# A change to a kernel

A Trainium2 kernel in raw Bass. Each change is traced through the code before it is run; then its result is given, and at the end why.

## The inputs

From the reference program:

~~~python
D_MODEL = 1024
BATCH = 1
SEQ = 512
DEPTH = 1
D_MIX = D_MODEL
RWKV_WIDTH = D_MIX // 2
RWKV_HEAD_DIM = 64
RWKV_HEADS = RWKV_WIDTH // RWKV_HEAD_DIM
DECAY_LORA = 64
ICLR_LORA = 64
GATE_LORA = 128
GLA_V_WIDTH = D_MIX - RWKV_WIDTH
GLA_HEADS = 4
GLA_DV = GLA_V_WIDTH // GLA_HEADS
GLA_DK = GLA_DV // 2
GLA_K_WIDTH = GLA_HEADS * GLA_DK
GLA_GATE_LORA = 16
GLA_TAU = 16.0
GLA_CHUNK = 16
N_GROUPS = 4
EXPERTS_PER_GROUP = 8
N_EXPERTS = N_GROUPS * EXPERTS_PER_GROUP
TOP_K = 2
D_EXPERT = 512
MOE_BLOCK = 128
RMS_EPS = 1e-6
RWKV_GN_EPS = 64e-5
RWKV_SPLITS = (RWKV_WIDTH, RWKV_WIDTH, RWKV_WIDTH, DECAY_LORA, DECAY_LORA, ICLR_LORA, ICLR_LORA, GATE_LORA)
GLA_SPLITS = (GLA_K_WIDTH, GLA_K_WIDTH, GLA_V_WIDTH, GLA_GATE_LORA, GLA_GATE_LORA, GLA_V_WIDTH)
RWKV_COLS = sum(RWKV_SPLITS)
D_IN_PROJ = RWKV_COLS + sum(GLA_SPLITS)
DEPTH_2 = 2
GRID_W = 64
CTX_LEN = 256
N_EVEN = (DEPTH_2 + 1) // 2
N_ODD = DEPTH_2 // 2
RNN_WIDTH = D_MODEL // 2
LRU_HEADS = 8
LRU_C = 8.0
def setup_inputs(seed=0):
    out = dict(first_inputs(seed))
    for name, value in second_inputs(seed + 1).items():
        if name != "x":
            out[name + "_2"] = value
    return out
def setup_inputs(seed=0):
    import zlib
    import numpy as np
    out = dict(_drawn_inputs(seed))
    spreads = {}
    factors = {'rw_a0_f': 2.746,
     'rw_a0_b': 2.721,
     'rw_ln_b': 4.363,
     'moe_b_coarse': 6.249,
     'moe_b_fine': 4.809,
     'conv_a_b_2': 3.578,
     'lru_br_2': 64.0,
     'lru_bi_2': 40.948,
     'conv_b_b_2': 8.0,
     'filt_freq_2': 2.812,
     'cf_b1_2': 8.0,
     'cf_dw_b_2': 8.0,
     'cf_ln_g_2': 2.759,
     'cf_ln_b_2': 32.71,
     'cf_b2_2': 24.053,
     'rw_w2_f': 3.108,
     'rw_w2_b': 2.674,
     'norm2_g_2': 2.678}
    for name, (base, spread) in spreads.items():
        noise = np.random.default_rng([zlib.crc32(name.encode()), seed]).standard_normal(out[name].shape)
        drawn = base * np.exp(spread * noise) if base else spread * noise
        out[name] = jnp.asarray(drawn.astype(out[name].dtype))
    for name, factor in factors.items():
        out[name] = (out[name] * factor).astype(out[name].dtype)
    return out
~~~

## The kernel

This version passes the check below. Parts that the changes do not touch are left out, as marked.

~~~python
import math
from contextlib import ExitStack
import numpy as np
import concourse.bass as bass
from concourse import mybir
ALU = mybir.AluOpType
ACT = mybir.ActivationFunctionType
F32 = mybir.dt.float32
F32R = mybir.dt.float32r
I32 = mybir.dt.int32
U32 = mybir.dt.uint32
AX = mybir.AxisListType
P = 128
D = 1024
KD = D // P
T = 512
KT = T // P
RMS_EPS = 1e-6
RW = 512
CT = RW // P
# ... lines 21 to 29 left out
RW_CHUNK, RW_LEVELS = 64, 6
# ... lines 31 to 71 left out
        self.sem, self.n = sem, 0
    def up(self, by=1):
        self.n += by
        return self.sem, by
class Since:
    def __init__(self, counter, ahead=0):
        self.counter, self.base = counter, counter.n + ahead
    def up(self, by=1):
        return self.counter.up(by)
    def at(self, n):
        return self.counter.sem, self.base + n
# ... lines 83 to 96 left out
    def put(name, v, rows=P):
# ... lines 98 to 138 left out
    tok, to = row % RW_CHUNK, np.arange(RW_CHUNK)[None, :]
# ... lines 140 to 150 left out
    cols.add("reset", np.tile(np.arange(T) % RW_CHUNK != 0, (P, 1)))
# ... lines 152 to 166 left out
def build(nc, A, out, vec_at, const_at):
    ctx = ExitStack()
    with ctx:
# ... lines 170 to 172 left out
        def sbuf(stack, name, shape, dt=F32):
            names[name] = names.get(name, 0) + 1
            if names[name] > 1:
                name = f"{name}_{names[name]}"
            return stack.enter_context(nc.sbuf_tensor("s_" + name, shape, dt))
        def place(name, at, shape, dt=F32):
            names[name] = names.get(name, 0) + 1
            return nc.alloc_sbuf_tensor_at(f"s_{name}_{names[name]}", shape, dt, offset=at)
        ps = ctx.enter_context(nc.psum_tensor("ps", [P, 8, 512], F32))
# ... lines 182 to 187 left out
        ident, ones, head_ones, before, spread = (table(n, P) for n in ("ident", "ones", "head_ones", "before", "spread"))
        slots, experts, overflows = table("slots", SLOTS), table("experts", N_EXP1), table("overflows", N_OVER)
        first4, first8 = table("first4", 4), table("first8", 8)
        def vcol(name, k, n=1):
            at = vec_at[name] + k
            return vec[:, at:at + n]
        inputs_in = signal("inputs_in")
        mm_done = signal("mm_done")
# ... lines 196 to 199 left out
        dve_out = signal("dve_out")
        act_out = signal("act_out")
# ... lines 202 to 216 left out
        def vlink(ins):
            ins.then_inc(*dve_step.up())
            nc.vector.wait_ge(dve_step.sem, dve_step.n)
# ... lines 220 to 300 left out
        class Modulation:
# ... lines 302 to 325 left out
            def vector(self, dve, first, end):
                for u in range(first, min(end, len(self.jobs))):
                    l, m, which = self.jobs[u]
# ... lines 329 to 352 left out
        def project_first(W, rows, masks, masks_in, parts, proj, gla_q, gla_k, gla_v, gla_gl, gla_og, sums, back, reset, jobs):
            w, spans = w_first, first_spans
            def flat(t):
                return t.rearrange("p c n -> p (c n)")
# ... lines 357 to 370 left out
            ends = {max(i for i, t in enumerate(tiles) if t[0] == u): u for u in range(len(spans))}
            starts = {min(i for i, t in enumerate(tiles) if t[0] == u): u for u in range(len(spans))}
            with ExitStack() as st:
# ... lines 374 to 383 left out
                spare = [flat(proj[:, 2 * t:2 * t + 2, :]) for t in range(KT)]
                warmed, gl_split, squared, ms_done, root_done = (Since(x) for x in (norm_dst, norm_sums_here, norm_squared, norm_ms, norm_root))
                diag_done, turned, x_hi, x_lo = (Since(x) for x in (norm_diag, norm_spread, norm_hi, norm_lo))
                m0, a0, v0, p0 = mm_done.n, act_evac.n, dve_out.n, pool_out.n
# ... lines 388 to 393 left out
                with nc.Block() as block:
# ... lines 395 to 406 left out
                    def _(pool):
                        nc.gpsimd.memset(pad[:], 0.0).then_inc(*pool_out.up())
# ... lines 409 to 447 left out
                    def _(act):
# ... lines 449 to 453 left out
                        for t in range(2, KT):
                            nc.scalar.activation(spare[t], rows[:, t, :], ACT.Square, accum_out=total[:, t:t + 1]).then_inc(*squared.up())
                        act.wait_ge(*ms_done.at(1))
                        nc.scalar.activation(root[:], ms[:], ACT.Sqrt).then_inc(*root_done.up())
                        W.split_hi(act, 0)
                        act.wait_ge(inputs_in.sem, 32)
                        for k in range(KD):
                            act.wait_ge(*turned.at(k + 1))
                            nc.scalar.activation(parts[0][:, k, :], ps[:, k, :], ACT.Copy, scale=vcol("ln1_w", k)).then_inc(*x_hi.up())
                        W.split_hi(act, 1)
                        act.wait_ge(small_here.sem, 48)
                        nc.scalar.activation(gl_parts[0][:], w_gl[:], ACT.Copy).then_inc(*gl_split.up())
# ... lines 466 to 471 left out
                        for i, (u, j, kind, idx) in enumerate(tiles):
                            act.wait_ge(mm_done.sem, m0 + i + 1)
                            src = ps[:, i % 8, :]
                            if kind == "rwkv":
                                if idx >= 3:
                                    act.wait_ge(dve_out.sem, v0 + idx - 2)
                                ins = nc.scalar.activation(pad[:, idx % 3, 1:T + 1], src, ACT.Copy)
                            elif kind == "qk":
                                dst = gla_q if idx < 2 else gla_k
# ... lines 481 to 497 left out
                            if i == z_end:
                                act.wait_ge(act_evac.sem, a0 + i + 1)
                                alink(nc.scalar.activation(flat(back), flat(back), ACT.Exp, scale=-1.0))
                                nc.scalar.activation(flat(back), flat(back), ACT.Ln, bias=1.0).then_inc(gates.sem, 1)
# ... lines 502 to 505 left out
                    def _(dve):
# ... lines 507 to 512 left out
                        dve.wait_ge(*squared.at(2))
# ... lines 514 to 516 left out
                        dve.wait_ge(inputs_in.sem, 32)
                        V.tensor_tensor(diag[:], bcast(ident, KT), rstd[:].unsqueeze(2).to_broadcast([P, KT, P]), ALU.mult).then_inc(*diag_done.up())
                        W.split_lo_unit(dve, 0)
                        for k in range(KD):
                            dve.wait_ge(*x_hi.at(k + 1))
                            V.scalar_tensor_tensor(parts[1][:, k, :], ps[:, k, :], vcol("ln1_w", k), parts[0][:, k, :].bitcast(F32), ALU.mult, ALU.subtract).then_inc(*x_lo.up())
# ... lines 523 to 525 left out
                        V.tensor_tensor(gl_parts[1][:], w_gl[:], gl_parts[0][:].bitcast(F32), ALU.subtract).then_inc(*gl_split.up())
                        for i, (u, j, kind, idx) in enumerate(tiles):
                            if kind == "rwkv":
                                dve.wait_ge(act_evac.sem, a0 + i + 1)
                                p, dst = pad[:, idx % 3, 1:T + 1], proj[:, idx, :]
                                vlink(nc.vector.tensor_tensor(dst, pad[:, idx % 3, 0:T], pad[:, idx % 3, 2:T + 2], ALU.add))
                                vlink(nc.vector.scalar_tensor_tensor(dst, dst, 0.5, p, ALU.mult, ALU.subtract))
                                nc.vector.scalar_tensor_tensor(dst, dst, vcol("rw_mu", idx), p, ALU.mult, ALU.add).then_inc(*dve_out.up())
# ... lines 534 to 536 left out
                                dve.wait_ge(gates.sem, 1)
                                vlink(nc.vector.tensor_tensor(flat(back), flat(back), flat(sums), ALU.add))
                            if i in (z_end + 3, z_end + 4):
                                d = i - z_end - 3
                                way = slice(None, None, -1) if d else slice(None)
                                for c in range(2):
                                    ins = nc.vector.tensor_tensor_scan(sums[:, 2 * d + c, way], reset, back[:, 2 * d + c, way], 0.0, ALU.mult, ALU.add)
                                vlink(ins)
                            if i == z_end + 5:
                                blocks = [x.rearrange("p c (b i) -> p (c b) i", i=GLA_SUB) for x in (back, sums)]
                                mid = blocks[1][:, :, GLA_SUB // 2:GLA_SUB // 2 + 1]
                                nc.vector.tensor_tensor(blocks[0], blocks[1], mid.to_broadcast([P, 4 * T // GLA_SUB, GLA_SUB]), ALU.subtract)
# ... lines 549 to 595 stand in the diff
            v0 = dve_evac.n
            jobs = [(src, dst, n) for src, dst in pairs for n in range(src.shape[2] // P)]
            with nc.Block() as block:
                @block.tensor
                def _(pe):
                    for j, (src, dst, n) in enumerate(jobs):
                        if j >= 8:
                            if j % 2:
                                pe.wait_ge(act_evac.sem, a0 + (j - 8) // 2 + 1)
                            else:
                                pe.wait_ge(dve_evac.sem, v0 + (j - 8) // 2 + 1)
                        n_c = src.shape[1]
                        for c in range(n_c):
                            last = nc.tensor.transpose(ps[:, j % 8, c * P:(c + 1) * P], src[:, c, n * P:(n + 1) * P], ident)
                        last.then_inc(*mm_done.up())
                @block.scalar
                def _(act):
                    for j, (src, dst, n) in enumerate(jobs):
                        if j % 2:
                            act.wait_ge(mm_done.sem, m0 + j + 1)
                            nc.scalar.activation(dst[:, n, :], ps[:, j % 8, 0:src.shape[1] * P], ACT.Copy).then_inc(*act_evac.up())
                @block.vector
                def _(dve):
                    for j, (src, dst, n) in enumerate(jobs):
# ... lines 620 to 709 stand in the diff
            C, N_STEP, BLK, TOP = RW_CHUNK, T // RW_CHUNK, 2 * CT, RW_LEVELS - 1
            qt, rt, kt, bt, tot, v_back = (bufs[n] for n in ("q", "r", "k", "b", "tot", "v_back"))
            X2, Z2, N2, RB2, RK2, S2, vt2, diag2 = (bufs[n] for n in ("X", "Z", "N", "RB", "RK", "S", "v_tok", "diag"))
            U, BT, rhs, sa, b_tok, k_tok = (bufs[n] for n in ("U", "BT", "rhs", "sa", "b_tok", "k_tok"))
            same, strict, incl = masks["same64"], masks["strict64"], masks["incl64"]
            first, first_t = masks["level0"], masks["level0_t"]
            rows = (slice(0, C), slice(C, 2 * C))
            blocks = [(d, c) for d in range(2) for c in range(CT)]
            def level(l):
                return masks["levels"][:, (l - 1) * (C // 2):l * (C // 2)]
            def part(ap, l, which):
                return ap.rearrange("p h (m two b) -> p h m two b", two=2, b=2 ** l)[:, :, :, which, :]
# ... lines 722 to 758 left out
            with ExitStack() as st:
                pe_did, dve_did, act_did, pool_did = (signal("rw_" + n) for n in ("pe", "dve", "act", "pool"))
                later = Modulation(st, side, at=(SCAN_AT["mod_w"], SCAN_AT["mod_silu"]))
                with nc.Block() as block:
                    @block.sync
                    def _(sp):
                        later.load(sp)
# ... lines 766 to 892 left out
                    def _(dve):
                        tt, sided = nc.vector.tensor_tensor, 0
                        dve.wait_ge(pool_did.sem, 1)
                        for i, job in enumerate(jobs):
# ... lines 897 to 900 left out
                            X, Z, N, RB, RK = (x[j % 2] for x in (X2, Z2, N2, RB2, RK2))
# ... lines 902 to 935 left out
        def rwkv_output(proj, y, kd_sum, g2, ahead):
            v_ = proj[:, 8:12, :]
            with ExitStack() as st:
                sq = sbuf(st, "gn_sq", [P, CT, T])
                m0, v0, a0 = mm_done.n, dve_out.n, act_out.n
# ... lines 941 to 943 left out
                    def _(sp):
                        ahead.load(sp, 0, 2)
                    @block.gpsimd
                    def _(pool):
                        ahead.split_lo(pool, 0, 2)
                        ahead.early = True
# ... lines 950 to 967 left out
                    def _(act):
                        ahead.split_hi(act, 0)
                        ahead.split_hi(act, 1)
                        act.wait_ge(dve_out.sem, v0 + CT + 1)
                        nc.scalar.activation(sq[:, 0, :], sq[:, 0, :], ACT.Sqrt).then_inc(*act_out.up())
# ... lines 973 to 992 left out
        def gla_mixer(q, k, v, sums, back, og, o, both):
            NT, C, N, HALF = 2, GLA_CHUNK, GLA_N, GLA_SUB
            limit = math.exp(GLA_CLAMP)
            rows = (slice(0, 64), slice(64, 128))
            def flat(t):
                return t.rearrange("p c n -> p (c n)")
            def way(t, d):
                return t[:, d * NT:(d + 1) * NT, :]
            def chunks(t, d):
                return way(t, d).rearrange("p c (n i) -> p (c n) i", i=C)
            with ExitStack() as st:
                ek, eq, kc, qc = (sbuf(st, "g_" + n, [P, 2 * NT, T]) for n in ("ek", "eq", "kc", "qc"))
                ex = sbuf(st, "g_ex", [P, 2 * NT, N * HALF])
                keys = [sbuf(st, f"g_keys{d}", [P, NT, N, 2 * C]) for d in range(2)]
                last_decay = sbuf(st, "g_last", [P, 2 * NT, N])
                kt = sbuf(st, "g_kt", [P, 2, N, NT, C])
                att = sbuf(st, "g_att", [P, 2, N, NT, C])
                S = sbuf(st, "g_S", [P, 2, N, NT, P])
                sq = sbuf(st, "g_sq", [P, 4, 512])
                on = sbuf(st, "g_on", [P, N, NT, P])
                mean, root, scale = (sbuf(st, "g_" + n, [P, N * NT]) for n in ("mean", "root", "scale"))
                to_end, exped, scaled_k, kt_ps, kt_sb, att_ps, att_sb, u_ps, state, qc_sb = (signal("gla_" + n) for n in ("to_end", "exped", "scaled", "kt_ps", "kt_sb", "att_ps", "att_sb", "u_ps", "state", "qc_sb"))
                o_ps, squared, meaned, rooted, normed, turned = (signal("gla_" + n) for n in ("o_ps", "squared", "meaned", "rooted", "normed", "turned"))
# ... lines 1016 to 1140 left out
                            dve.wait_ge(exped.sem, EXP[(d, "ex")])
# ... lines 1142 to 1195 left out
        route_weights_here = signal("route_weights_here")
        route_zeroed = signal("route_zeroed")
        route_src_hi = signal("route_src_hi")
        route_src_lo = signal("route_src_lo")
        route_shift_done = signal("route_shift_done")
        route_x_based = signal("route_x_based")
        route_x_done = signal("route_x_done")
        route_xw_done = signal("route_xw_done")
        route_sq_done = signal("route_sq_done")
        route_total_done = signal("route_total_done")
        route_bias_here = signal("route_bias_here")
        route_scored = signal("route_scored")
        route_ms_done = signal("route_ms_done")
        route_root_done = signal("route_root_done")
        route_rstd_done = signal("route_rstd_done")
        route_lg_done = signal("route_lg_done")
        route_row_done = signal("route_row_done")
        route_row_out = signal("route_row_out")
        route_row_hi = signal("route_row_hi")
# ... lines 1215 to 1438 left out
                def _(sp):
                    R.sync_weights(sp, A["moe_w_route"], A["moe_b_route"], R.row_bias[0:1, :])
                    R.sync_ring(sp, load_ahead)
                @block.gpsimd
                def _(pool):
                    R.gpsimd(pool)
# ... lines 1445 to 1457 left out
                def _(act):
                    R.scalar_tiles(act)
                    act.wait_ge(dve_out.sem, v0 + 1)
                    nc.scalar.activation(t4[:], t4[:], ACT.Exp).then_inc(*act_out.up())
                    R.scalar_rows(act, 0, 3)
                    act.wait_ge(dve_out.sem, v0 + 2)
                    nc.scalar.activation(col["e2"][:], col["e2"][:], ACT.Exp).then_inc(*act_out.up())
                    R.scalar_rows(act, 3, 2 * KT)
# ... lines 1466 to 1549 left out
                def _(sp):
                    R.sync_weights(sp, A["router_2"][l], A["router_2"][l].rearrange("(p k) e -> p k e", p=P), w_dealt[:])
                    R.sync_ring(sp, load_ahead, True)
                @block.gpsimd
                def _(pool):
                    R.gpsimd(pool)
# ... lines 1556 to 1572 left out
                def _(act):
                    R.scalar_tiles(act)
                    act.wait_ge(dve_out.sem, v0 + 1)
                    nc.scalar.activation(lg[:], lg[:], ACT.Exp).then_inc(*act_out.up())
                    R.scalar_rows(act, 0, 2 * KT)
# ... lines 1578 to 1751 left out
                    def _(pool):
                        nc.gpsimd.memset(Y_hi[:].bitcast(F32), 0.0).then_inc(zeroed.sem, 1)
                        nc.gpsimd.memset(Y_lo[:].bitcast(F32), 0.0).then_inc(zeroed.sem, 1)
                        nc.gpsimd.memset(GT[:].bitcast(F32), 0.0).then_inc(zeroed.sem, 1)
# ... lines 1756 to 1953 left out
                    def _(pool):
                        nc.gpsimd.memset(hid[:], 0.0).then_inc(mm.sem, 1)
                        pool.wait_ge(mm.sem, 1)
                        nc.gpsimd.memset(G[:], 0.0).then_inc(dve_did.sem, 1)
# ... lines 1958 to 2006 left out
                    def _(act):
                        n = blocks(act)
                        with act.If(n > 0):
                            with act.Fori(0, N_OVER) as o:
                                with act.If(o < n):
                                    act.wait_ge(mm.sem, o * NP + p_at["gate"] + 1)
                                    act.wait_ge(dve_did.sem, o * NV + 1)
                                    nc.scalar.activation(hid[0:SLOTS, :], ps[0:SLOTS, 2, :], ACT.Silu).then_inc(silu.sem, 1)
# ... lines 2015 to 2119 left out
                    def _(sp):
                        M.load(sp)
# ... lines 2122 to 2281 left out
                        def scan(j):
                            way = slice(None, None, -1) if j >= CT else slice(None)
                            return V.tensor_tensor_scan(h[:, j, way], r[:, j, way], i_[:, j, way], 0.0, ALU.mult, ALU.add)
# ... lines 2285 to 2345 left out
        def lru_and_filters(xa, gates, rate, start, total, spec, Kc, Ks, at):
# ... lines 2347 to 2372 left out
            with nc.Block() as block:
                @block.sync
                def _(sp):
                    for dst, src in ((z[:], A["hy_z"]), (w1[:], A["filt_w1_2"]), (w2[:], A["filt_w2_2"])):
                        sp.dma_start(dst, src).then_inc(*hidden_in.up(16))
                    for dst, src in ((w3[:], A["filt_w3_2"]), (win[:], A["hy_window"].rearrange("(t p) c -> p t c", p=P)),
                                     (spec[:], A["hy_spectrum"].rearrange("(t p) f -> p t f", p=P))):
                        sp.dma_start(dst, src).then_inc(*tables_in.up(16))
# ... lines 2381 to 2444 left out
                def _(dve):
# ... lines 2446 to 2472 left out
                    def scan(j):
                        dve.wait_ge(pool_out.sem, p0 + j + 1)
                        dve.wait_ge(act_out.sem, a0 + 4 * n_j + j + 1)
                        vlink(V.tensor_tensor(i_[:, j, :], i_[:, j, :], th[:, j, :], ALU.mult))
                        way = slice(None, None, -1) if j >= CT else slice(None)
                        V.tensor_tensor_scan(h[:, j, way], r[:, j, way], i_[:, j, way], start[:, j:j + 1], ALU.mult, ALU.add).then_inc(*dve_out.up())
# ... lines 2479 to 2498 left out
                def _(pool):
                    for j in range(n_j):
                        pool.wait_ge(act_out.sem, a0 + n_j + j + 1)
                        nc.gpsimd.tensor_tensor(i_[:, j, :], i_[:, j, :], xa[:, j % CT, :], ALU.mult).then_inc(*pool_out.up())
                    for c in range(CT):
                        pool.wait_ge(dve_out.sem, v0 + n_j + CT + c + 1)
                        nc.gpsimd.tensor_tensor(h[:, CT + c, :], h[:, CT + c, :], h[:, c, :], ALU.add).then_inc(*pool_out.up())
                        pool.wait_ge(pool_out.sem, p0 + n_j + c + 1)
                        nc.gpsimd.tensor_tensor(total[:, c, :], total[:, c, :], h[:, CT + c, :], ALU.mult)
        def hyena_conv(o, z, to, gates, spec, inv, inv_here, Kc, Ks, ahead, at):
            with ExitStack() as st:
# ... lines 2510 to 2518 left out
                m0, a0, v0, e0 = mm_done.n, act_evac.n, dve_out.n, dve_evac.n
# ... lines 2520 to 2522 left out
                    def _(sp):
                        if not ahead.loaded:
                            sp.dma_start(inv[:], A["hy_inverse"].rearrange("(f p) t -> p f t", p=P)).then_inc(inv_here.sem, 16)
                            ahead.load(sp, 0, 2)
                            ahead.loaded = True
# ... lines 2528 to 2639 left out
        def conformer(W, u, acc, at, shift, ahead, loaded):
# ... lines 2641 to 2649 left out
            squared, in_dst, in_hi, in_lo = (Since(norm_squared), signal("cf_squared_odd")), Since(norm_dst), Since(norm_hi), Since(norm_lo)
            gated, mixed, meaned, centred, ln_squared, ln_scaled = (signal("cf_" + n) for n in ("gated", "mixed", "meaned", "centred", "squared", "scaled"))
            m0, a0, p0 = mm_done.n, act_out.n, pool_out.n
# ... lines 2653 to 2655 left out
            with nc.Block() as block:
                @block.sync
                def _(sp):
                    W.load(sp, loaded)
                    W.all_split(sp)
                    ahead.load(sp, 0, 2)
                @block.gpsimd
                def _(pool):
                    nc.gpsimd.memset(inverse[:], 1.0 / D).then_inc(*pool_out.up())
# ... lines 2665 to 2727 left out
                def _(dve):
# ... lines 2729 to 2745 left out
                    for m in range(KD):
                        dve.wait_ge(act_out.sem, a0 + m + 1)
                        V.scalar_tensor_tensor(u[:, m, :], bank(m, 0), vcol("cf_b1_2", m), sig[:, m % 2, :], ALU.add, ALU.mult).then_inc(gated.sem, 1)
                        W.split_lo_unit(dve, m + 2)
                        dve.wait_ge(gated.sem, m + 1)
# ... lines 2751 to 2759 left out
                    for c in range(KD):
                        V.tensor_tensor(acc[:, c, :], acc[:, c, :], ps[:, MEAN, :], ALU.subtract).then_inc(centred.sem, 1)
# ... lines 2762 to 2766 left out
                    for c in range(KD):
                        V.scalar_tensor_tensor(acc[:, c, :], acc[:, c, :], vcol("cf_ln_g_2", c), L.spread, ALU.mult, ALU.mult).then_inc(ln_scaled.sem, 1)
        def norm_and_store(gain, gain_here):
            with ExitStack() as st:
# ... lines 2771 to 2776 left out
                turned, summed, meaned, rooted, scaled_rows = signal("out_turned"), signal("out_summed"), signal("out_meaned"), signal("out_rooted"), signal("out_scaled")
                s0 = stored.n
                with nc.Block() as block:
                    @block.sync
                    def _(sp):
                        for t in range(KT):
                            sp.wait_ge(scaled_rows.sem, 2 * t + 2)
                            sp.dma_start(out[t * P:(t + 1) * P, :], rows[:, t, :]).then_inc(*stored.up(16))
                        sp.wait_ge(stored.sem, s0 + 16 * KT)
                    @block.tensor
                    def _(pe):
                        for t in range(KT):
                            for half in range(2):
                                for c in range(4):
                                    last = nc.tensor.transpose(ps[:, 2 * t + half, c * P:(c + 1) * P], xT[:, half * 4 + c, t * P:(t + 1) * P], ident)
                                last.then_inc(turned.sem, 1)
                    @block.scalar
                    def _(act):
                        for t in range(KT):
                            for half in range(2):
                                act.wait_ge(turned.sem, 2 * t + half + 1)
                                nc.scalar.activation(square[:, half, :], ps[:, 2 * t + half, :], ACT.Square, accum_out=part[:, t, half:half + 1]).then_inc(summed.sem, 1)
                            act.wait_ge(meaned.sem, t + 1)
                            nc.scalar.activation(root[:, t:t + 1], ms[:, t:t + 1], ACT.Sqrt).then_inc(rooted.sem, 1)
                    @block.vector
                    def _(dve):
                        V = nc.vector
                        dve.wait_ge(gain_here.sem, 16)
                        for t in range(KT):
                            at = slice(t, t + 1)
                            dve.wait_ge(summed.sem, 2 * t + 2)
                            vlink(V.tensor_tensor(ms[:, at], part[:, t, 0:1], part[:, t, 1:2], ALU.add))
                            V.tensor_scalar(ms[:, at], ms[:, at], 1.0 / D, RMS_EPS, ALU.mult, ALU.add).then_inc(meaned.sem, 1)
                            dve.wait_ge(rooted.sem, t + 1)
# ... lines 2811 to 2820 left out
        with ExitStack() as blk1:
            mix = sbuf(blk1, "mix", [P, 2 * CT, T])
            with ExitStack() as mixers:
# ... lines 2824 to 2827 left out
                masks = {n: mk[:, const_at[n] - first_mask:const_at[n] - first_mask + size] for n, size in sizes.items()}
                proj = sbuf(mixers, "proj", [P, 15, T])
                with ExitStack() as gla:
                    gla_q = sbuf(gla, "gla_q", [P, 2, T])
                    gla_k = sbuf(gla, "gla_k", [P, 2, T])
                    gla_v = sbuf(gla, "gla_v", [P, GLA_N, 2, P])
                    gla_gl = sbuf(gla, "gla_gl", [32, T])
                    gla_og = sbuf(gla, "gla_og", [P, CT, T])
                    with ExitStack() as first:
                        rows = mix[:].rearrange("p (t h) n -> p t (h n)", h=2)
                        parts = [sbuf(first, f"h_part{j}", [P, KD, T], F32R) for j in range(2)]
                        W = first_weights(first)
                        project_first(W, rows, mk, A["consts"][:, const_at["base_end"] + 1:], parts, proj, gla_q, gla_k, gla_v, gla_gl, gla_og, mix[:, 0:CT, :], mix[:, CT:2 * CT, :], masks["reset"], [(0, m, 0) for m in range(MOD_COLS)])
                    gla_mixer(gla_q, gla_k, gla_v, mix[:, 0:CT, :], mix[:, CT:2 * CT, :], gla_og, mix[:, CT:2 * CT, :], masks["both64"])
                with ExitStack() as rwkv:
                    w2 = sbuf(rwkv, "w2s", [P, RW])
                    a2 = sbuf(rwkv, "a2s", [P, RW])
# ... lines 2845 to 2856 stand in the diff
                        for n in ("X", "Z", "N", "RB", "RK", "v_tok"):
                            bufs[n] = [old.pop(), old.pop()]
                        for n in ("S", "diag"):
                            bufs[n] = [sbuf(scan, "rw_" + n, [P, 2 * CT, RW_CHUNK]) for _ in range(2)]
                        bufs["U"] = {l: sbuf(scan, "rw_U", [P, 2 * CT, RW_CHUNK]) for l in range(1, RW_LEVELS)}
                        for n in ("BT", "rhs", "sa", "b_tok", "k_tok"):
                            bufs[n] = sbuf(scan, "rw_" + n, [P, 2 * CT, RW_CHUNK])
                        rwkv_scan(bufs, proj[:, 8:12, :], mix[:, 0:CT, :], masks, [(0, m, 1) for m in range(16)] + [(1, m, 0) for m in range(MOD_SCAN)])
                    W = square_weights(FIRST_W_AT, A["w_out"])
                    rwkv_output(proj, mix[:, 0:CT, :], kd_sum, g2, W)
            with ExitStack() as moe:
# ... lines 2868 to 2884 left out
                N = EvenInputs(NORM_AT)
# ... lines 2886 to 2890 left out
        def moe_choice(l, W, src, norm, shift, out_gate, gate, bias=None, load_also=None):
# ... lines 2892 to 2944 left out
    ins = {"vectors": vectors.array(), "consts": consts.array(), "gla_gw2": gw2, "x": a["x"][0], "w_in": a["w_in"][0]}
    for name in ("rw_w2_f", "rw_w2_b", "rw_a2_f", "rw_a2_b", "rw_g2", "w_out"):
        ins[name] = a[name][0]
# ... lines 2948 to 2951 left out
        ins[name] = a[name][0]
# ... lines 2953 to 2955 left out
        ins[name] = a[name][0]
    for name in ("w_mod_2", "router_2", "exp_w1_2", "exp_w3_2", "exp_w2_2"):
        ins[name] = a[name]
# ... lines 2959 to 2969 left out
    ins, vec_at, const_at = layout(inputs)
    nc = bacc.Bacc("TRN2", target_bir_lowering=False, num_devices=1)
    A = {name: nc.dram_tensor(f"in_{name}", v.shape, mybir.dt.from_np(v.dtype), kind="ExternalInput").ap() for name, v in ins.items()}
# ... lines 2973 to 2976 left out
~~~

## The check

Each version is built for the chip and then run in the instruction-level simulator with its race detector on. The run must end, and the outputs must be finite and agree with the reference within bounds. A version can fail by a data race, a semaphore race, a deadlock, NaN or inf, wrong values, a read of memory that it has not written, or a refusal by the build. The simulator fills memory that was never written with NaN and refuses most reads of bytes that still belong to an earlier tile.

## Change 1, to the kernel above

~~~diff
--- before.py
+++ after.py
@@ -549,47 +549,6 @@
                             M.vector(dve, until[i - 1] if i else 0, until[i])
                         M.all_done(dve)
                         finish_modulation(0)
-        def rwkv_keys(proj, kk, w2, a2, g2, lnk):
-            r_, k_, v_ = proj[:, 0:4, :], proj[:, 4:8, :], proj[:, 8:12, :]
-            with ExitStack() as st:
-                sq = sbuf(st, "sq", [P, CT, T])
-                m0, a0, v0, l0 = mm_done.n, act_out.n, dve_out.n, inputs_in.n
-                with nc.Block() as block:
-                    @block.sync
-                    def _(sp):
-                        sp.dma_start(w2[0:64, :], A["rw_w2_f"]).then_inc(*inputs_in.up(16))
-                        sp.dma_start(w2[64:128, :], A["rw_w2_b"]).then_inc(*inputs_in.up(16))
-                        sp.dma_start(a2[0:64, :], A["rw_a2_f"]).then_inc(*inputs_in.up(16))
-                        sp.dma_start(a2[64:128, :], A["rw_a2_b"]).then_inc(*inputs_in.up(16))
-                        sp.dma_start(g2[:], A["rw_g2"]).then_inc(*inputs_in.up(16))
-                        sp.wait_ge(inputs_in.sem, l0 + 80)
-                    @block.vector
-                    def _(dve):
-                        for c in range(CT):
-                            vlink(nc.vector.tensor_scalar(kk[:, c, :], k_[:, c, :], vcol("rw_k_k", c), None, ALU.mult))
-                            nc.vector.tensor_tensor(sq[:, c, :], kk[:, c, :], kk[:, c, :], ALU.mult).then_inc(*dve_out.up())
-                        dve.wait_ge(act_out.sem, a0 + 1)
-                        vlink(nc.vector.tensor_scalar(sq[:, 0, :], sq[:, 0, :], 1e-12, None, ALU.max))
-                        nc.vector.reciprocal(sq[:, 1, :], sq[:, 0, :]).then_inc(*dve_out.up())
-                        for c in range(CT):
-                            dve.wait_ge(mm_done.sem, m0 + 2 + c)
-                            nc.vector.tensor_tensor(kk[:, c, :], kk[:, c, :], ps[:, 1 + c, :], ALU.mult)
-                    @block.tensor
-                    def _(pe):
-                        for c in range(CT):
-                            pe.wait_ge(dve_out.sem, v0 + c + 1)
-                            last = nc.tensor.matmul(ps[32 * c:32 * c + 32, 0, :], head_ones[:, 0:P:4], sq[:, c, :], start=True, stop=True)
-                        last.then_inc(*mm_done.up())
-                        pe.wait_ge(dve_out.sem, v0 + CT + 1)
-                        for c in range(CT):
-                            r = slice(32 * c, 32 * c + 32)
-                            nc.tensor.matmul(ps[:, 1 + c, :], spread[r, :], sq[r, 1, :], start=True, stop=True).then_inc(*mm_done.up())
-                    @block.scalar
-                    def _(act):
-                        act.wait_ge(mm_done.sem, m0 + 1)
-                        nc.scalar.activation(sq[:, 0, :], ps[:, 0, :], ACT.Sqrt).then_inc(*act_out.up())
-                        nc.scalar.activation(proj[:, 14, :], proj[:, 14, :], ACT.Sigmoid)
-                        nc.scalar.activation(proj[:, 12, :], proj[:, 12, :], ACT.Tanh)
         def to_tokens(pairs):
             m0 = mm_done.n
             a0 = act_evac.n
@@ -620,90 +579,156 @@
                         if j % 2 == 0:
                             dve.wait_ge(mm_done.sem, m0 + j + 1)
                             nc.vector.tensor_copy(dst[:, n, :], ps[:, j % 8, 0:src.shape[1] * P]).then_inc(*dve_evac.up())
-        def rwkv_prepare(proj, kk, w2, a2, kd_sum, bufs, reset):
+        def rwkv_inputs(proj, kk, w2, a2, g2, kd_sum, bufs, spare, reset):
             r_, k_, v_ = proj[:, 0:4, :], proj[:, 4:8, :], proj[:, 8:12, :]
             qt, rt, kt, bt, tot, v_back = (bufs[n] for n in ("q", "r", "k", "b", "tot", "v_back"))
+            sq = kt[:, 1]
             decay = math.exp(-0.5)
+            w0_at, a0_at = ("rw_w0_f", "rw_w0_b"), ("rw_a0_f", "rw_a0_b")
             def flat(t):
                 return t[:, :, :].rearrange("p c n -> p (c n)")
+            squared, summed, inverted, spreaded, scaled_keys = (Since(x) for x in (route_sq_done, route_scored, route_rstd_done, route_row_done, route_xw_done))
+            tanh_done, low_done, sig_done, rooted, kd_done, exped = (Since(x) for x in (route_row_out, mm_done, route_row_hi, route_root_done, route_bias_here, act_out))
+            kept, scanned, subbed, ex_read, decayed = (Since(x) for x in (route_ms_done, route_total_done, route_src_lo, route_x_done, route_lg_done))
+            here, gate_here = Since(inputs_in), Since(route_weights_here)
             with ExitStack() as st:
                 sg, cc, ex, a_, kd2 = (sbuf(st, "rw_" + n, [P, CT, T]) for n in ("sg", "cc", "ex", "a", "kd"))
                 keep = sbuf(st, "rw_keep", [P, CT])
-                m0, a0, v0 = mm_done.n, act_out.n, dve_out.n
-                PER_ACT, PER_DVE = 2 * CT + 6, 4
+                sgs, ccs, as_, kds = (sg, spare), (cc, v_back), (a_, qt[:, 1]), (kd_sum, kd2)
+                EX, SG, CC, TOT = 1, 2, 3, 4
                 with nc.Block() as block:
+                    @block.sync
+                    def _(sp):
+                        for to, name in ((w2[0:64, :], "rw_w2_f"), (w2[64:128, :], "rw_w2_b"), (a2[0:64, :], "rw_a2_f"), (a2[64:128, :], "rw_a2_b")):
+                            sp.dma_start(to, A[name]).then_inc(*here.up(16))
+                        sp.dma_start(g2[:], A["rw_g2"]).then_inc(*gate_here.up(16))
+                        sp.wait_ge(*here.at(64))
+                        sp.wait_ge(*gate_here.at(16))
                     @block.tensor
                     def _(pe):
-                        for d in range(2):
+                        def head_sums(c):
+                            pe.wait_ge(*squared.at(c + 1))
+                            nc.tensor.matmul(ps[32 * c:32 * c + 32, 0, :], head_ones[:, 0:P:4], sq[:, c, :], start=True, stop=True).then_inc(*summed.up())
+                        def low_w(d, c):
                             rows = slice(64 * d, 64 * d + 64)
-                            for j in range(2 * CT):
-                                if d == 1:
-                                    pe.wait_ge(act_out.sem, a0 + j + 1)
-                                c, w, x = j % CT, (w2, a2)[j // CT], proj[rows, 12 + j // CT, :]
-                                nc.tensor.matmul(ps[:, j, :], w[rows, c * P:(c + 1) * P], x, start=True, stop=True).then_inc(*mm_done.up())
+                            nc.tensor.matmul(ps[:, 4 + c, :], w2[rows, c * P:(c + 1) * P], proj[rows, 12, :], start=True, stop=True).then_inc(*low_done.up())
+                        def low_a(d, c, bank):
+                            rows = slice(64 * d, 64 * d + 64)
+                            nc.tensor.matmul(ps[:, bank, :], a2[rows, c * P:(c + 1) * P], proj[rows, 13, :], start=True, stop=True).then_inc(*low_done.up())
+                        head_sums(0)
+                        head_sums(1)
+                        pe.wait_ge(*here.at(64))
+                        pe.wait_ge(*tanh_done.at(1))
+                        low_w(0, 0)
+                        low_w(0, 1)
+                        head_sums(2)
+                        head_sums(3)
+                        low_w(0, 2)
+                        low_w(0, 3)
+                        for c in range(CT):
+                            pe.wait_ge(*sig_done.at(c + 1))
+                            low_a(0, c, 4 + c)
+                        pe.wait_ge(*inverted.at(1))
+                        for c in range(CT):
+                            r = slice(32 * c, 32 * c + 32)
+                            nc.tensor.matmul(ps[:, c, :], spread[r, :], sq[r, 1, :], start=True, stop=True).then_inc(*spreaded.up())
+                        for c in range(CT):
+                            pe.wait_ge(*sig_done.at(CT + c + 1))
+                            low_w(1, c)
+                        for c in range(CT):
+                            pe.wait_ge(*scaled_keys.at(c + 1))
+                            low_a(1, c, c)
                     @block.scalar
                     def _(act):
-                        for d in range(2):
-                            w0, ka0 = ("rw_w0_b", "rw_a0_b") if d else ("rw_w0_f", "rw_a0_f")
-                            kd = kd2 if d else kd_sum
-                            if d == 1:
-                                act.wait_ge(dve_out.sem, v0 + PER_DVE)
-                            for j in range(2 * CT):
-                                c, name, dst = j % CT, (w0, ka0)[j // CT], (sg, a_)[j // CT]
-                                act.wait_ge(mm_done.sem, m0 + d * 2 * CT + j + 1)
-                                nc.scalar.activation(dst[:, c, :], ps[:, j, :], ACT.Sigmoid, bias=vcol(name, c)).then_inc(*act_out.up())
-                            act.wait_ge(act_out.sem, a0 + d * PER_ACT + 2 * CT)
-                            act.wait_ge(dve_out.sem, v0 + d * PER_DVE + 1)
+                        def sigmoids(d, which):
                             for c in range(CT):
-                                ins = nc.scalar.activation(kd[:, c, :], a_[:, c, :], ACT.Identity, bias=keep[:, c:c + 1], scale=vcol("rw_k_a", c))
-                            ins.then_inc(*act_out.up())
-                            act.wait_ge(dve_out.sem, v0 + d * PER_DVE + 2)
-                            nc.scalar.activation(flat(ex), flat(cc), ACT.Exp, scale=decay).then_inc(*act_out.up())
-                            act.wait_ge(dve_out.sem, v0 + d * PER_DVE + 3)
-                            nc.scalar.activation(flat(sg), flat(sg), ACT.Exp, scale=-decay).then_inc(*act_out.up())
-                            act.wait_ge(act_out.sem, act_out.n)
-                            nc.scalar.activation(flat(cc), flat(cc), ACT.Exp, scale=-decay).then_inc(*act_out.up())
-                            act.wait_ge(act_out.sem, act_out.n)
-                            ends = cc[:, :, 0:T:RW_CHUNK] if d else cc[:, :, RW_CHUNK - 1:T:RW_CHUNK]
+                                n = (2 * d + which) * CT + c
+                                bank = c if d and which else 4 + c
+                                act.wait_ge(*low_done.at(n + 1))
+                                nc.scalar.activation((sgs, as_)[which][d][:, c, :], ps[:, bank, :], ACT.Sigmoid, bias=vcol((w0_at, a0_at)[which][d], c)).then_inc(*sig_done.up())
+                        def gains(d):
+                            act.wait_ge(*kept.at(1))
+                            act.wait_ge(*sig_done.at((2 * d + 2) * CT))
+                            for c in range(CT):
+                                ins = nc.scalar.activation(kds[d][:, c, :], as_[d][:, c, :], ACT.Identity, bias=keep[:, c:c + 1], scale=vcol("rw_k_a", c))
+                            ins.then_inc(*kd_done.up())
+                        def decays(d):
+                            act.wait_ge(*scanned.at(d + 1))
+                            if d:
+                                act.wait_ge(*ex_read.at(1))
+                            nc.scalar.activation(flat(ex), flat(ccs[d]), ACT.Exp, scale=decay).then_inc(*exped.up())
+                            act.wait_ge(*subbed.at(d + 1))
+                            nc.scalar.activation(flat(sgs[d]), flat(sgs[d]), ACT.Exp, scale=-decay).then_inc(*exped.up())
+                            act.wait_ge(*exped.at(4 * d + EX))
+                            nc.scalar.activation(flat(ccs[d]), flat(ccs[d]), ACT.Exp, scale=-decay).then_inc(*exped.up())
+                            act.wait_ge(*exped.at(4 * d + CC))
+                            ends = ccs[d][:, :, 0:T:RW_CHUNK] if d else ccs[d][:, :, RW_CHUNK - 1:T:RW_CHUNK]
                             to = tot[:, :, d * CT:(d + 1) * CT].rearrange("p n c -> p c n")
-                            nc.scalar.activation(to[:, :, ::-1] if d else to, ends, ACT.Copy).then_inc(*act_out.up())
-                            if d == 0:
-                                nc.scalar.activation(v_back[:, :, ::-1], v_[:, :, :], ACT.Copy).then_inc(*act_out.up())
+                            nc.scalar.activation(to[:, :, ::-1] if d else to, ends, ACT.Copy).then_inc(*exped.up())
+                        nc.scalar.activation(proj[:, 12, :], proj[:, 12, :], ACT.Tanh).then_inc(*tanh_done.up())
+                        sigmoids(0, 0)
+                        act.wait_ge(*summed.at(CT))
+                        nc.scalar.activation(sq[:, 0, :], ps[:, 0, :], ACT.Sqrt).then_inc(*rooted.up())
+                        sigmoids(0, 1)
+                        nc.scalar.activation(proj[:, 14, :], proj[:, 14, :], ACT.Sigmoid)
+                        gains(0)
+                        sigmoids(1, 0)
+                        sigmoids(1, 1)
+                        decays(0)
+                        gains(1)
+                        decays(1)
+                        act.wait_ge(*exped.at(4 + TOT))
+                        act.wait_ge(*decayed.at(2))
+                        nc.scalar.activation(v_back[:, :, ::-1], v_[:, :, :], ACT.Copy)
                     @block.vector
                     def _(dve):
                         V = nc.vector
-                        for d in range(2):
-                            kd = kd2 if d else kd_sum
-                            ad, vd = a0 + d * PER_ACT, v0 + d * PER_DVE
-                            def way(ap):
-                                return ap[:, :, ::-1] if d else ap
-                            q, r, k, b = (way(x[:, d]) for x in (qt, rt, kt, bt))
-                            if d == 0:
-                                V.tensor_scalar(keep[:], vcol("rw_k_a", 0, CT), -1.0, 1.0, ALU.mult, ALU.add).then_inc(*dve_out.up())
-                            else:
-                                V.tensor_copy(keep[:], keep[:]).then_inc(*dve_out.up())
+                        def scan(d):
                             for c in range(CT):
-                                dve.wait_ge(act_out.sem, ad + c + 1)
-                                x, s = (cc[:, c, ::-1], sg[:, c, ::-1]) if d else (cc[:, c, :], sg[:, c, :])
+                                dve.wait_ge(*sig_done.at(2 * d * CT + c + 1))
+                                x, s = (ccs[1][:, c, ::-1], sgs[1][:, c, ::-1]) if d else (cc[:, c, :], sg[:, c, :])
                                 ins = V.tensor_tensor_scan(x, reset, s, 0.0, ALU.mult, ALU.add)
-                            ins.then_inc(*dve_out.up())
-                            dve.wait_ge(dve_out.sem, vd + 2)
-                            V.tensor_tensor(flat(sg), flat(cc), flat(sg), ALU.subtract).then_inc(*dve_out.up())
-                            dve.wait_ge(act_out.sem, ad + 2 * CT + 1)
-                            vlink(V.tensor_tensor(flat(kd), flat(kd), flat(k_), ALU.mult))
-                            V.tensor_tensor(flat(a_), flat(a_), flat(kk), ALU.mult)
-                            dve.wait_ge(act_out.sem, ad + 2 * CT + 2)
-                            vlink(V.tensor_tensor(k, kd[:, :, :], ex[:, :, :], ALU.mult))
-                            V.scalar_tensor_tensor(b, a_[:, :, :], -1.0, ex[:, :, :], ALU.mult, ALU.mult)
-                            dve.wait_ge(act_out.sem, ad + 2 * CT + 3)
-                            V.tensor_tensor(q, kk[:, :, :], sg[:, :, :], ALU.mult)
-                            dve.wait_ge(act_out.sem, ad + 2 * CT + 4)
-                            ins = V.tensor_tensor(r, r_[:, :, :], cc[:, :, :], ALU.mult)
-                            if d == 1:
-                                vlink(ins)
-                                ins = V.tensor_tensor(flat(kd_sum), flat(kd_sum), flat(kd2), ALU.add)
-                            ins.then_inc(*dve_out.up())
-                        dve.wait_ge(dve_out.sem, v0 + 2 * PER_DVE)
+                            ins.then_inc(*scanned.up())
+                        def less_own(d):
+                            dve.wait_ge(*scanned.at(d + 1))
+                            V.tensor_tensor(flat(sgs[d]), flat(ccs[d]), flat(sgs[d]), ALU.subtract).then_inc(*subbed.up())
+                        def keys(d):
+                            dve.wait_ge(*kd_done.at(d + 1))
+                            vlink(V.tensor_tensor(flat(kds[d]), flat(kds[d]), flat(k_), ALU.mult))
+                        def gated(d):
+                            V.tensor_tensor(flat(as_[d]), flat(as_[d]), flat(kk), ALU.mult)
+                        def products(d):
+                            q, r, k, b = ((x[:, d, :, ::-1] if d else x[:, d]) for x in (qt, rt, kt, bt))
+                            dve.wait_ge(*exped.at(4 * d + EX))
+                            vlink(V.tensor_tensor(k, kds[d][:, :, :], ex[:, :, :], ALU.mult))
+                            V.scalar_tensor_tensor(b, as_[d][:, :, :], -1.0, ex[:, :, :], ALU.mult, ALU.mult).then_inc(*ex_read.up())
+                            dve.wait_ge(*exped.at(4 * d + SG))
+                            dve.wait_ge(*ex_read.at(d + 1))
+                            V.tensor_tensor(q, kk[:, :, :], sgs[d][:, :, :], ALU.mult)
+                            dve.wait_ge(*exped.at(4 * d + TOT))
+                            V.tensor_tensor(r, r_[:, :, :], ccs[d][:, :, :], ALU.mult).then_inc(*decayed.up())
+                        for c in range(CT):
+                            vlink(V.tensor_scalar(kk[:, c, :], k_[:, c, :], vcol("rw_k_k", c), None, ALU.mult))
+                            V.tensor_tensor(sq[:, c, :], kk[:, c, :], kk[:, c, :], ALU.mult).then_inc(*squared.up())
+                        V.tensor_scalar(keep[:], vcol("rw_k_a", 0, CT), -1.0, 1.0, ALU.mult, ALU.add).then_inc(*kept.up())
+                        scan(0)
+                        less_own(0)
+                        dve.wait_ge(*rooted.at(1))
+                        vlink(V.tensor_scalar(sq[:, 0, :], sq[:, 0, :], 1e-12, None, ALU.max))
+                        V.reciprocal(sq[:, 1, :], sq[:, 0, :]).then_inc(*inverted.up())
+                        for c in range(CT):
+                            dve.wait_ge(*spreaded.at(c + 1))
+                            V.tensor_tensor(kk[:, c, :], kk[:, c, :], ps[:, c, :], ALU.mult).then_inc(*scaled_keys.up())
+                        keys(0)
+                        scan(1)
+                        dve.wait_ge(*scaled_keys.at(CT))
+                        gated(0)
+                        products(0)
+                        less_own(1)
+                        keys(1)
+                        gated(1)
+                        products(1)
+                        vlink(V.tensor_tensor(flat(kd_sum), flat(kd_sum), flat(kd2), ALU.add))
                         for c in range(CT):
                             V.scalar_tensor_tensor(kd_sum[:, c, :], r_[:, c, :], vcol("rw_r_k", c), kd_sum[:, c, :], ALU.mult, ALU.mult)
         def rwkv_scan(bufs, v_, y, masks, side):
@@ -2845,12 +2870,11 @@
                     g2 = sbuf(rwkv, "g2s", [P, RW])
                     kk = sbuf(rwkv, "rw_kk", [P, CT, T])
                     kd_sum = sbuf(rwkv, "rw_kd_sum", [P, CT, T])
-                    rwkv_keys(proj, kk, w2, a2, g2, None)
                     with ExitStack() as scan:
                         bufs = {n: sbuf(scan, "rw_" + n, [P, 2, CT, T]) for n in ("q", "r", "k", "b")}
                         bufs["v_back"] = sbuf(scan, "rw_v_back", [P, CT, T])
                         bufs["tot"] = sbuf(scan, "rw_tot", [P, T // RW_CHUNK, 2 * CT])
-                        rwkv_prepare(proj, kk, w2, a2, kd_sum, bufs, masks["reset"])
+                        rwkv_inputs(proj, kk, w2, a2, g2, kd_sum, bufs, mix[:, 0:CT, :], masks["reset"])
                         def again(t, n):
                             return [t.rearrange("p c n -> p (c n)")[:, m * T:(m + 1) * T].rearrange("p (h i) -> p h i", i=RW_CHUNK) for m in range(n)]
                         old = again(proj[:, 0:8, :], 8) + again(kk[:, :, :], 4)
~~~

### Trace

1. Diff in order.
 - `rwkv_keys` goes, with its `sq` tensor, its block boundary and its `mm_done`, `act_out`, `dve_out` and `inputs_in` uses.
 - `rwkv_prepare` becomes `rwkv_inputs`: sync loads w2/a2/g2, and `sq = kt[:, 1]`. Direction 1 uses `spare` (mix 0:CT) for sg, `v_back` for cc, `qt[:, 1]` for a and `kd2` for the keys.
 - Signals are thirteen `route_*` plus `mm_done`, `act_out`, `inputs_in` and `route_weights_here`. PE uses banks 0-3 for head sums, spread and the last a-products, and banks 4-7 for the rest. The call sites change accordingly.

2. Loads. Four DMAs on `here` add 64 and PE waits `here.at(64)`, the full sum, so no partial count can meet it. g2 counts alone on `gate_here`, which sync waits at 16. The removed wait was `l0 + 80`, which is now 64 plus 16. PE also waits `tanh_done.at(1)` before reading proj 12. proj 13 is not modified here.

3. Can the first half deadlock?
 - DVE issues four squares with no outside wait, so `squared` reaches 4. PE does head_sums 0 and 1, then low_w 0 and 1, head_sums 2 and 3, low_w 2 and 3.
 - ACT does Tanh, then sigmoids n=0..3 on `low_done` 1..4. Next comes `summed.at(4)`, Sqrt and `rooted`. PE low_a(0,c) waits sig c+1, and ACT n=4..7 waits `low_done` 5..8.
 - DVE scan(0) waits sig 1..4, then rooted, then gives inverted. No cycle.

4. Second half.
 - PE spread gives `spreaded` 1..4 and DVE gives `scaled_keys` 1..4. low_w(1,c) waits sig 5..8, and low_a(1,c) waits `scaled_keys` c+1.
 - ACT gains(0) needs kept and sig 8; sigmoids(1,*) need `low_done` 9..16. DVE keys(0) needs `kd_done` 1, given before those sigmoids. scan(1) needs sig 9..12.
 - ACT decays(0) needs scanned 1 and subbed 1, both early. products(0) needs exped 1, 2, 4.
 - decays(1) needs `ex_read` 1 from products(0), and subbed 2 from less_own(1), which follows products(0). gains(1) precedes decays(1), so keys(1) receives `kd_done` 2. The last ACT waits are exped 8 and decayed 2. All are met.

5. Is a PSUM bank read and written at once?
 - Bank 0: head sums fill four quadrants, ACT reads after summed 4, and spread(0) writes after inverted, which follows rooted. DVE reads bank c after spreaded c+1. low_a(1,c,c) waits `scaled_keys` c+1, and ACT reads after `low_done` 13+c.
 - Banks 4-7: low_a(0,c) waits sig c+1, the reader of low_w(0,c). low_w(1,c) waits sig 5+c, the reader of low_a(0,c). The Trainium skill's PSUM page makes bank and quadrant the hazard unit, and every shared bank changes hands behind a semaphore.

6. `sq` in `kt[:, 1]`. Does Sqrt overwrite sq 0 before PE reads it? ACT waits `summed.at(CT)`, all four reads. Reciprocal writes sq 1 after rooted, hence after head_sums(1). Spread matmuls read sq 1 after inverted. products(1) writes `kt[:, 1]` long after DVE waited `spreaded.at(4)`. Closed.

7. `as_[1]` in `qt[:, 1]`. ACT writes it by sig 16, gains(1) reads it after `sig_done.at(16)`, and gated(1) rewrites it after `kd_done` 2. b reads it, and q then writes the same bytes, reversed. Is that ordered? `dve.wait_ge(*ex_read.at(d + 1))` waits for b of this direction. b reads after the vlink on k; that k was issued behind gated in the strict FIFO, and its completion wait drains the pipe before b starts. products(0) writes only `qt[:, 0]`.

8. `ccs[1]` in `v_back`.
 - Scan writes it in reverse, then ACT Exp reads it after scanned 2. less_own(1) reads it, and the in-place decay Exp comes after subbed 2 and exped 5. The tot copy waits exped 7 and r waits exped 8.
 - The final write of reversed v waits `exped.at(4 + TOT)` = 8 and `decayed.at(2)`. Both readers are finished.

9. `spare` = mix 0:CT. It previously held GLA sums, and the printed call shows that mixer's output `o` going to mix CT:2CT, so those bytes hold nothing kept. The scan's `y` writes it in a later block. sgs[1] goes sigmoid, scan, subtract, Exp, q: waits scanned 2, subbed 2, exped 6.

10. `ex` and direction 0. ACT's second EX overwrites ex after `ex_read.at(1)`; b(0) was issued after k(0) was awaited, so both readers are over. sg and cc of direction 0 are not reused by direction 1. gated(0) writes a_ after `kd_done` 1, which ACT gives after its reads. It reads kk after `scaled_keys.at(CT)`.

11. keep and kd_sum. keep is written once and `kept.at(1)` guards both gains. keys(1) is vlinked, so kd2 is complete before the sum; the sum is vlinked before the r_k products. The old first kd_sum product reader, k(0), is vlinked too.

12. Are two names the same counter? The seventeen signals are pairwise distinct. Each has one increasing engine or the DMA queue: `ex_read` and `decayed` are DVE, `kd_done` and `exped` ACT, `summed`, `spreaded` and `low_done` PE. The route names are bound by `signal(...)` in the enclosing function before the call runs. Does the later router still count rightly? `up` moves `n` and `Since` bases on it, but the router's own bases are left out. `route_bias_here` carries 2 before any later DMA use; the DMA page advises dedicating a semaphore that is 0 at first DMA use. Whether that signal takes DMA increments is not printed.

13. Legality and space. Only PE writes the matmul banks; ACT and DVE read one PSUM input each. The `[P,2,CT,T]` slices give three-dimensional APs, and flat regions stay contiguous. `sq` is dropped and five CT×T tensors plus keep remain as before, so the peak does not grow. Values follow the old formulas, with kk normalized before gated and q.

14. Weighing. No fault was found. The riskiest access is q written over `qt[:, 1]` just after b reads it, closed by `ex_read.at(d + 1)`; next is the v_back overwrite, closed by exped 8 and decayed 2. Remaining doubt is the unseen router use of the borrowed signals. The forecast is a pass.

Verdict before the run: it passes the check (chance of passing: 86 in 100).

### Result

The version passed the check. It also gave the right result on a Trainium2 chip.

## Why change 1 passed

A near version failed with a semaphore race:

~~~text
SemaphoreRace: PE (I-2205) waits for semaphore $100 inputs_in >= 96, which can be met by SP (I-2192) (incremented it to 48), SP (I-2193) (incremented it to 64), SP (I-2194) (incremented it to 80), SP (I-2195) (incremented it to 96) and also by SP (I-2193) (incremented it to 64), SP (I-2194) (incremented it to 80), SP (I-2195) (incremented it to 96), SP (I-2196) (incremented it to 112): on hardware the wait may pass after either.
~~~

From that version to this one:

~~~diff
--- before.py
+++ after.py
@@ -591,5 +591,5 @@
             tanh_done, low_done, sig_done, rooted, kd_done, exped = (Since(x) for x in (route_row_out, mm_done, route_row_hi, route_root_done, route_bias_here, act_out))
             kept, scanned, subbed, ex_read, decayed = (Since(x) for x in (route_ms_done, route_total_done, route_src_lo, route_x_done, route_lg_done))
-            here = Since(inputs_in)
+            here, gate_here = Since(inputs_in), Since(route_weights_here)
             with ExitStack() as st:
                 sg, cc, ex, a_, kd2 = (sbuf(st, "rw_" + n, [P, CT, T]) for n in ("sg", "cc", "ex", "a", "kd"))
@@ -600,7 +600,9 @@
                     @block.sync
                     def _(sp):
-                        for to, name in ((w2[0:64, :], "rw_w2_f"), (w2[64:128, :], "rw_w2_b"), (a2[0:64, :], "rw_a2_f"), (a2[64:128, :], "rw_a2_b"), (g2[:], "rw_g2")):
+                        for to, name in ((w2[0:64, :], "rw_w2_f"), (w2[64:128, :], "rw_w2_b"), (a2[0:64, :], "rw_a2_f"), (a2[64:128, :], "rw_a2_b")):
                             sp.dma_start(to, A[name]).then_inc(*here.up(16))
-                        sp.wait_ge(*here.at(80))
+                        sp.dma_start(g2[:], A["rw_g2"]).then_inc(*gate_here.up(16))
+                        sp.wait_ge(*here.at(64))
+                        sp.wait_ge(*gate_here.at(16))
                     @block.tensor
                     def _(pe):
~~~

The easiest place to break was the PE wait that starts the `w2` and `a2` matmuls while loads are in flight. All four weight loads raise `inputs_in`, and `pe.wait_ge(*here.at(64))` asks for the sum of exactly those four. What keeps it sound is `sp.dma_start(g2[:], A["rw_g2"]).then_inc(*gate_here.up(16))`: the fifth load counts on `route_weights_here`.

In the near version `g2` was the fifth entry of the loop and also raised `inputs_in`. The base was 32, so the PE wait was for 96. The message lists increments to 48, 64, 80 and 96 as one way to meet it, and 64, 80, 96 and 112 as another. The second leaves out SP I-2192, likely the first `w2` load, and counts I-2196, likely `g2`. PE could then read rows of `w2` that had not landed.

The rule is in the message and in the Trainium skill's DMA page: engines finish independently, and loads in flight on one semaphore can fill each other's count. Waiting for the sum of every load that can be outstanding on the semaphore is safe; waiting for less is not, unless each load left out is ordered after the wait or after the loads that the wait counts. The near version's own `sp.wait_ge(*here.at(80))` was such a full sum, but it held back SP, not PE. The near version on a chip: not run.

The trace in hindsight. Step 2 decided it: four loads add 64, PE waits for the full sum, and "g2 counts alone on `gate_here`". Two counts are false. Step 1, "Signals are thirteen `route_*` plus `mm_done`, `act_out`, `inputs_in` and `route_weights_here`": there are fourteen besides `route_weights_here`. Step 12, "The seventeen signals are pairwise distinct": there are eighteen, and they are distinct. Step 12 left open how the router uses the borrowed signals, on left-out lines. The simulator pass and the right result on the chip settle that doubt for this kernel, though the lines remain unseen.

To carry over. When a change lets an engine start after some of the loads issued together, check that no other load in flight raises the semaphore it waits on, unless that load is ordered after the wait or after the loads that the wait counts. Without such an order, the wait must equal the sum of all increments that can be outstanding there, or the later load needs its own semaphore.
